# A change to a kernel

A Trainium2 kernel in raw Bass. Each change is traced through the code before it is run; then its result is given, and at the end why.

## The inputs

From the reference program:

~~~python
D_MODEL = 1024
BATCH = 1
SEQ = 1024
DEPTH = 1
CHUNK = 64
PLE_DIM = 256
EPS = 1e-6
A_HEADS = 4
A_DK = 128
A_DV = 128
A_WIDTH = A_HEADS * A_DV
B_HEADS = 8
B_HD = 64
B_WIDTH = B_HEADS * B_HD
B_LEFT_CHUNKS = 8
B_BAND = (B_LEFT_CHUNKS + 1) * CHUNK
MAX_REL = 128
N_REL = 2 * MAX_REL + 1
D_FF = ((8 * D_MODEL // 3 + 255) // 256) * 256
IN_SIZES = (A_HEADS * A_DK, A_HEADS * A_DK, A_WIDTH, A_WIDTH,
            B_WIDTH, B_WIDTH, B_WIDTH,
            D_MODEL, D_MODEL)
D_IN = sum(IN_SIZES)
DEPTH_2 = 2
N_A = max(1, DEPTH_2 // 2)
N_B = DEPTH_2 - N_A
D_RNN = 1280
RNN_BLOCKS = 10
RNN_BW = D_RNN // RNN_BLOCKS
CONV_WIDTH = 4
LRU_C = 8.0
N_HEADS = 8
QK_NOPE = 128
QK_ROPE = 64
V_DIM = 128
KV_RANK = 256
Q_RANK = 384
ROPE_THETA = 10000.0
Q_BLOCK = 128
ATTN_SCALE = (QK_NOPE + QK_ROPE) ** -0.5
_drawn_inputs = setup_inputs
def setup_inputs(seed=0):
    out = dict(first_inputs(seed))
    for name, value in second_inputs(seed + 1).items():
        if name != "x":
            out[name + "_2"] = value
    return out
def setup_inputs(seed=0):
    import zlib
    import numpy as np
    out = dict(_drawn_inputs(seed))
    spreads = {}
    factors = {'norm_mix_g': 6.799,
     'hgrn_onorm_g': 8.0,
     'attn_qnorm_g': 8.0,
     'attn_knorm_g': 8.0,
     'attn_rel_bias': 6.69,
     'norm_ffn_g': 6.873,
     'norm_ple_g': 8.0,
     'norm_a_2': 6.205,
     'b_rg_2': 8.0,
     'b_ig_2': 8.0,
     'norm_kv_2': 8.0,
     'kv_norm_2': 8.0,
     'norm_b_2': 8.0,
     'q_norm_2': 8.0,
     'final_norm_2': 2.838}
    for name, (base, spread) in spreads.items():
        noise = np.random.default_rng([zlib.crc32(name.encode()), seed]).standard_normal(out[name].shape)
        drawn = base * np.exp(spread * noise) if base else spread * noise
        out[name] = __import__('jax').numpy.asarray(drawn.astype(out[name].dtype))
    for name, factor in factors.items():
        out[name] = (out[name] * factor).astype(out[name].dtype)
    return out
~~~

## The kernel

This version passes the check below. Parts that the changes do not touch are left out, as marked.

~~~python
import numpy as np
from contextlib import ExitStack
import concourse.bass as bass
from concourse import mybir
F32 = mybir.dt.float32
F32R = mybir.dt.float32r
ACT = mybir.ActivationFunctionType
ALU = mybir.AluOpType
AX = mybir.AxisListType
P = 128
D = 1024
S = 1024
HALF = 512
EPS = 1e-6
DC = D // P
# ... lines 16 to 18 left out
D_FF = 2816
FF_GROUPS = (8, 8, 6)
# ... lines 21 to 25 left out
LEVELS = (64, 32, 16, 8, 4, 2, 1)
NT = S // P
G_MIX, G_FFN, G_PLE, G_A, G_KV, G_B, G_FIN = 0, 8, 16, 24, 32, 40, 48
V_ONORM, V_QN, V_KN = 56, 57, 58
V_CB, V_LAM, V_BR, V_BI, V_CW = 59, 69, 79, 89, 99
V_KVN, V_CQN, V_EPS, V_CFAR, V_ONE = 139, 141, 144, 145, 153
# ... lines 32 to 41 left out
STAGE = {}
_u = _t = 0
# ... lines 44 to 50 stand in the diff
def mla_fillers(n):
    H, r = n // 8, n % 8
    return [16 * (H // 2) + i for i in MLA_FILLERS[H % 2][r]] if H < 7 else []
K_UNIT = STAGE["uqr0"][0]
UNITS = LOADS - 10
MM_PER_UNIT = 16
GH = 2
CG = GH * P
# ... lines 59 to 73 left out
def source_of(u):
    for stage in ("za0", "za1"):
        u0, _, n, _, _ = STAGE[stage]
        if u0 <= u < u0 + n:
            return ZA_SOURCE[ZA_ORDER[(u - u0) // 2]] + GH * int(stage[2]) + (u - u0) % 2
    for stage in GATE_FIRST:
        u0, _, n, _, _ = STAGE[stage]
        if u0 <= u < u0 + n:
            return 12 + gate_unit(stage, u - u0)
    if FF_UNIT <= u < FF_UNIT + 2 * FF:
        return u + 8 * ff_group((u - FF_UNIT) // 2)[0]
    for g in range(3):
        u0, _, n, _, _ = STAGE[f"dn{g}"]
        if u0 <= u < u0 + n:
            return FF_UNIT + 2 * sum(FF_GROUPS[:g + 1]) + 8 * g + u - u0
    for stage, first in (("zqk", 0), ("zv", 8)):
        u0, _, n, _, _ = STAGE[stage]
        if u0 <= u < u0 + n:
            return first + u - u0
    return u
BAND_UNITS = 8
FF = D_FF // P
FF_UNIT = STAGE["gu"][0]
# ... lines 97 to 99 left out
FF_ORDER = [(0, 1), (0, 2), (0, 5), (0, 3), (0, 6), (1, 1), (1, 2), (0, 7), (1, 5), (0, 4), (1, 3), (1, 6), (1, 7), (1, 4)]
FF_ORDER += [(n, p) for n in range(2, FF) for p in PRODUCTS]
# ... lines 102 to 107 stand in the diff
    g = 0 if m < 8 else 1 if m < 16 else 2
    return g, m - 8 * g
def half_of(h):
    return slice(h * HALF, (h + 1) * HALF)
def items_of(eng, n, body, start=0):
    first = start // 2
# ... lines 114 to 127 left out
def await_at_least(eng, semaphore, count):
    if not isinstance(count, int) or count > 0:
        eng.wait_ge(semaphore, count)
def fused_kernel(nc, a):
    ctx = ExitStack()
    with ctx:
        def sem(name):
            return ctx.enter_context(nc.semaphore(name))
        BASE = (nc.sbuf_base + 31) // 32 * 32
        REG = 32768
        def at(name, shape, off, dt=F32):
            return nc.alloc_sbuf_tensor_at(name, shape, dt, offset=BASE + off)
        def R(r, kib=0):
            return r * REG + kib * 1024
        RING = R(5)
        w_staged = at("w_staged", [P, 2, 1024], RING)
        w_high = at("w_high", [P, 2, 1024], RING + 8192, F32R)
        w_low = at("w_low", [P, 2, 1024], RING + 16384, F32R)
        MISC = RING + 24576
        rstd = at("rstd", [P, S], MISC)
        sq = at("squares", [P, 2, S], MISC + 4096)
        acc = at("square_sum", [P, S], MISC + 12288)
# ... lines 150 to 153 left out
        derived = at("derived_vectors", [P, 80], MISC + 21504 + 640)
        stat = at("softmax_stats", [P, 16], MISC + 21504 + 960)
        def V(c, n=1):
            return vec[:, c:c + n]
# ... lines 158 to 160 left out
        def full(name, region, dt=F32, kib=0, chunks=8):
            return at(name, [P, chunks, S], R(region, kib), dt)
        def f32(t):
            return t.bitcast(F32)
        ps = ctx.enter_context(nc.psum_tensor("ps", [P, 8, HALF], F32))
# ... lines 166 to 200 left out
        x2 = full("x_mid", 2)
        blocks = {p: [at(f"h_ffn_{name}_{part}", [P, 4, HALF], R(r, k + 8 * i), F32R) for i, part in enumerate(("high", "low"))]
                  for p, name, r, k in ((1, "first_early", 0, 0), (2, "second_early", 0, 16), (5, "first_change", 1, 0), (3, "second_late", 1, 16),
                                        (6, "corner", 3, 0), (7, "late_change", 3, 16), (4, "corner_less_early", 4, 0))}
        raw_blocks = {p: at(f"h_ffn_{name}_raw", [P, 4, HALF], R(r, k + 8)) for p, name, r, k in
                      ((5, "first_change", 1, 0), (6, "corner", 3, 8), (7, "late_change", 3, 16), (4, "corner_less_early", 4, 0))}
        late_staged = at("w_staged_late", [P, 2, 1024], R(4, 16))
        slot_late = [at(f"w_{n}_late", [P, HALF], R(4, k), F32R) for n, k in (("high", 24), ("low", 26))]
        sums = at("weight_sums", [P, 2, HALF], R(4, 28))
# ... lines 210 to 222 stand in the diff
        yH, yL = full("rnn_y_high", 2, F32R, 0, RB), full("rnn_y_low", 3, F32R, 8, RB)
        conv = at("rnn_conv", [P, S], MISC + 4096)
        convH, convL = at("rnn_conv_high", [P, S], MISC + 8192, F32R), at("rnn_conv_low", [P, S], R(4, 16), F32R)
# ... lines 226 to 255 left out
        s_load = [sem(f"unit_loaded{j}") for j in range(2)]
        s_value_load = sem("value_columns_loaded")
        s_split = sem("unit_split")
        s_mm = sem("tile_done")
# ... lines 260 to 263 left out
        s_h = sem("chunk_high")
        s_l = sem("chunk_low")
# ... lines 266 to 269 left out
        s_wh = sem("unit_high")
# ... lines 271 to 273 left out
        s_vT, s_vt = sem("v_transposed"), sem("v_by_token")
# ... lines 275 to 280 left out
        s_hT, s_hTe = sem("keys_transposed"), sem("keys_by_token")
        s_hU, s_hst, s_hO, s_hOe = sem("state_update"), sem("state_new"), sem("hgrn_o"), sem("hgrn_o_read")
        s_h2, s_hn, s_hrstd, s_hw = sem("o_squared"), sem("o_summed"), sem("o_rstd"), sem("o_normed")
        s_hout, s_oh, s_ol = sem("o_gated"), sem("branch_high"), sem("branch_low")
# ... lines 285 to 291 stand in the diff
        s_wri, s_wrh, s_wrl = sem("gate_weights_loaded"), sem("gate_weights_high"), sem("gate_weights_low")
        s_ri, s_sg, s_ix, s_a, s_T, s_rs, s_rw = [sem(f"rnn_{n}") for n in ("products", "sigmoid", "ix", "a", "tanh", "sqrt", "chain")]
        s_yg, s_yh, s_yl = sem("rnn_y"), sem("rnn_y_high"), sem("rnn_y_low")
        s_xs5, s_xld5, s_cconst = sem("x_spilled_2"), sem("x_reloaded_2"), sem("mla_constants")
        s_c2, s_cs, s_crstd, s_cw, s_cwh, s_cwl = [sem(f"latent_{n}") for n in ("square", "sum", "rstd", "chain", "high", "low")]
# ... lines 297 to 299 left out
        s_krH, s_krL, s_qrH, s_qrL = [sem(f"{n}_rope_{part}") for n in "kq" for part in ("high", "low")]
        s_qnH = sem("nope_high")
        s_y7h, s_y7l = sem("mla_y_high"), sem("mla_y_low")
        class Continued:
            def __init__(self, semaphore, start):
                self.semaphore, self.start = semaphore, start
            def at(self, count):
                return self.semaphore, self.start + count
        weight_sum, weight_low = Continued(s_lD, 28), Continued(s_kb, 4)
        weight_high, copied = Continued(s_lE, 28), Continued(s_hOe, 16)
        product_done, result_read, result_scaled = Continued(s_hO, 16), Continued(s_lP, 36), Continued(s_lQ, 28)
        result_sum = Continued(s_hw, 8)
# ... lines 312 to 317 stand in the diff
        last_squares, last_sums = Continued(s_first_high, 1), Continued(s_first_low, 1)
        block = ctx.enter_context(nc.Block())
        def base(stage):
            u0, t0, n, T, C = STAGE[stage]
            return u0, t0, n * T, MM_PER_UNIT // (2 * T)
        def mm_count(stage, item, h):
            u0, _, _, inc = base(stage)
            return item * (2 * inc) + (MM_PER_UNIT * u0 + inc * (h + 1))
# ... lines 326 to 350 left out
        def weight_slot(k):
# ... lines 352 to 354 left out
            return [w[:, s // 2, s % 2 * HALF:s % 2 * HALF + HALF] for w in (w_high, w_low)]
        def act_scratch(m):
            return a["gates"][m] if m < 16 else a["x_spill_rnn"][:, m - 16]
# ... lines 358 to 363 stand in the diff
                u = 2 * i + j
                await_at_least(sp, s_split, u - 1)
                sp.dma_start(w_staged[:, j], a["weights"][bass.ds(u - shift, 1)].rearrange("u p n -> p (u n)")).then_inc(s_load[j], 16)
            def load_columns(u, unit, chunks, width, first, n, place, signal):
# ... lines 368 to 385 left out
            def load_unit(u):
                await_at_least(sp, s_split, u - 1)
                sp.dma_start(w_staged[:, u % 2], a["weights"][source_of(u)]).then_inc(s_load[u % 2], 16)
# ... lines 389 to 403 left out
            def load_pair(n):
                if n == 1:
                    sp.wait_ge(s_mm, MM_PER_UNIT * FF_UNIT)
                if n >= 2:
                    sp.wait_ge(*weight_low.at(product_index(n - 2, 4) + 1))
                for i in range(2):
                    u = FF_UNIT + 2 * n + i
                    if n == 0:
                        sp.wait_ge(s_split, u - 1)
                    sp.dma_start(staged(n, i), a["weights"][source_of(u)]).then_inc(pair_loaded[n % 2][i], 16)
            def store_act(m):
                sp.wait_ge(s_act, 2 * m + 2)
# ... lines 416 to 448 stand in the diff
            items_of(sp, K_UNIT + 20, lambda i, j: load(i, j, 2), K_UNIT + 12)
            items_of(sp, LOADS, lambda i, j: load(i, j, 10), K_UNIT + 20)
            for n, h in enumerate((1, 0)):
                for first, last in ((0, 2), (2, 4), (4, 6), (6, 7), (7, 8)):
                    sp.wait_ge(s_fin, DC * n + last)
                    sp.dma_start(a["outT"][:, first:last, half_of(h)], out_sb[:, first:last, half_of(h)]).then_inc(s_out, 16)
            sp.wait_ge(s_out, 10 * 16)
        @block.gpsimd
        def _(pool):
            def split_high(i, j, loads_elsewhere=0):
                u = 2 * i + j
                pool.wait_ge(s_load[j], (i + (1 - loads_elsewhere)) * 16)
                if not (isinstance(i, int) and i == 0):
                    pool.wait_ge(s_mm, (u - 1) * MM_PER_UNIT)
                nc.gpsimd.tensor_tensor(derived[0:1, 72:73], w_staged[0:1, j, 0:1], w_staged[0:1, j, 0:1], ALU.add)
                nc.gpsimd.tensor_copy(w_high[:, j], w_staged[:, j]).then_inc(s_wh, 1)
            def split_low(i, j):
                pool.wait_ge(s_wh, 2 * i + j + 1)
                nc.gpsimd.tensor_tensor(w_low[:, j], w_staged[:, j], f32(w_high[:, j]), ALU.subtract).then_inc(s_split, 1)
            def split(i, j, loads_elsewhere=0):
# ... lines 469 to 475 stand in the diff
            def level_difference(g, n):
# ... lines 477 to 481 left out
                size, part = LEVELS[n // 2], half_part(n % 2)
# ... lines 483 to 519 left out
            def weight_lowered(n, p):
                k = product_index(n, p)
                pool.wait_ge(*weight_high.at(k + 1))
                H, L = weight_slot(k)
# ... lines 524 to 560 left out
            for n in range(2, FF):
# ... lines 562 to 564 left out
                change_of_all(n)
                weight_lowered(n, 5)
# ... lines 567 to 580 stand in the diff
            items_of(pool, K_UNIT, split_late, u0 + 2)
            for u in range(K_UNIT, K_UNIT + 12):
                if (u - K_UNIT) % 3 == 2:
                    pool.wait_ge(s_value_load, 16 * ((u - K_UNIT) // 3 + 1))
                if u > K_UNIT and (u - K_UNIT) % 3 == 0:
                    pool.wait_ge(s_mm, MM_PER_UNIT * (u - 3) + MLA_COUNT[13])
                split_late(u // 2, u % 2)
            pool.wait_ge(s_mm, MM_PER_UNIT * (K_UNIT + 9) + MLA_COUNT[13])
# ... lines 589 to 601 left out
        def band_sum(p, e, inverse=0):
            c, j, _ = band.items[p]
# ... lines 604 to 625 left out
        def _(pe):
            def tile(stage, i, j, slot, width, column, chunks, rhs, first_wait=None, between=None, low_chunk=None):
                u0, t0, _, inc = base(stage)
                def bank_read(h):
                    await_at_least(pe, s_free[bank_of(stage, j, h)], use_of(stage, i, j))
                def chunk(h, n, c, r, low_r=None):
                    low_r = r if low_r is None else low_r
                    bank, tok = bank_of(stage, j, h), half_of(h)
                    wH = w_high[:, slot, c * width + column:c * width + column + P]
                    wL = w_low[:, slot, c * width + column:c * width + column + P]
# ... lines 636 to 660 left out
            def gemm(stage, rhs, ready, hook=None, chunk0=0, between_last=None, low_chunk=None):
                u0, t0, n, T, C = STAGE[stage]
                def unit(i, j, between=None):
                    pe.wait_ge(s_split, 2 * i + (j + u0 + 1))
                    first = isinstance(i, int) and i == 0 and j == 0
                    tile(stage, i, j, (u0 + j) % 2, P, 0, [(c, chunk0 + c) for c in range(C)], rhs, ready if first else None, between, low_chunk)
                    if first and hook:
                        hook()
                if between_last:
                    items_of(pe, n - 2, unit)
                    unit(n // 2 - 1, 0)
                    unit(n // 2 - 1, 1, between_last)
                else:
                    items_of(pe, n, unit)
# ... lines 675 to 908 left out
            def product(n, p):
# ... lines 910 to 919 left out
                for c in range(4):
# ... lines 921 to 924 left out
                    columns = slice(c * P, (c + 1) * P)
                    nc.tensor.matmul(ps[:, bank], wH[:, columns], H[:, c], start=c == 0, stop=False)
                    before_last = nc.tensor.matmul(ps[:, bank], wH[:, columns], L[:, c], start=False, stop=False)
                    last = nc.tensor.matmul(ps[:, bank], wL[:, columns], H[:, c], start=False, stop=c == 3)
                if p == 4:
                    before_last.then_inc(s_mm, 2 * MM_PER_UNIT)
                last.then_inc(product_done.semaphore, 1)
# ... lines 932 to 934 left out
            for n, p in FF_ORDER:
# ... lines 936 to 947 stand in the diff
                    pe.wait_ge(*ready)
                for u in range(n):
                    pe.wait_ge(s_split, u0 + u + 1)
# ... lines 951 to 957 left out
            def rnn_gates(n):
# ... lines 959 to 961 left out
                for g in range(2):
                    wH, wL = [w[:, g * P:(g + 1) * P] for w in (w_riH, w_riL)]
# ... lines 964 to 1001 left out
            def mla_matmuls(m, i_tile, pitch, chunks, column, high_low, h):
                bank, slot = mla_bank(m), i_tile % 2
                H, L = high_low
                for c in range(chunks):
                    wH = w_high[:, slot, c * pitch + column:c * pitch + column + P]
                    wL = w_low[:, slot, c * pitch + column:c * pitch + column + P]
# ... lines 1008 to 1135 left out
        def _(act):
            def split_x(q, x, H, gain, ready=None, squares=True, late=0, n=DC):
                def chunk(i, j):
                    m = 2 * i + j
                    if ready:
                        ready(i, j)
                    if squares:
                        await_at_least(act, s_l, m + (8 * q + late - 1))
                        last = nc.scalar.activation(sq[:, j], chunk_of(x, m), ACT.Square)
                    if H is not None:
                        last = nc.scalar.activation(chunk_of(H, m), chunk_of(x, m), ACT.Copy, scale=vec[:, bass.ds(m + gain, 1)])
                    last.then_inc(s_h, 1)
                items_of(act, n, chunk)
# ... lines 1149 to 1160 left out
            def updated(stage):
                return lambda i, j: act.wait_ge(s_free[bank_of(stage, j, 1)], use_of(stage, i, j) + 1)
# ... lines 1163 to 1356 left out
            def block_heightened(p, c, scale=1.0):
                H = blocks[p][0]
# ... lines 1359 to 1443 left out
            n = FF - 1
            weight_heightened(n, 3)
            first_copied(n)
            weight_heightened(n, 6)
# ... lines 1448 to 1470 stand in the diff
                act.wait_ge(s_free[bank_of("pleg", j, 1)], use_of("pleg", i, j) + 1)
                nc.scalar.activation(tmp[:], tmp[:], ACT.Sigmoid).then_inc(s_sig, 1)
                act.wait_ge(s_pz, m + 1)
                await_at_least(act, s_l, m + (8 * 3 - 1))
                nc.scalar.activation(sq[:, j], chunk_of(x2, m), ACT.Square)
                nc.scalar.activation(chunk_of(h4H, m), chunk_of(x2, m), ACT.Copy, scale=vec[:, bass.ds(m + G_A, 1)]).then_inc(s_h, 1)
                act.dma_start(chunk_of(a["x_spill_rnn"], m), chunk_of(x2, m)).then_inc(s_xs3, 16)
# ... lines 1478 to 1630 left out
        def _(dve):
            def low_of(L, source, H):
                return nc.vector.tensor_tensor(L, source, f32(H), ALU.subtract)
            def split_x(q, x, H, L, gain, before=None, squares=True, late=0, n=DC):
                def chunk(i, j):
                    m = 2 * i + j
                    if before:
                        before(i, j)
                    if q == 0 and isinstance(i, int) and m == 0:
                        for h in range(2):
                            dve.wait_ge(*((s_first_high, 1) if h == 0 else (s_h, 1)))
                            nc.vector.scalar_tensor_tensor(out=L[:, 0, half_of(h)], in0=x[:, 0, half_of(h)], scalar=V(gain), in1=f32(H[:, 0, half_of(h)]),
                                                           op0=ALU.mult, op1=ALU.subtract).then_inc(s_first_low if h == 0 else s_l, 1)
                        return
                    dve.wait_ge(s_h, m + (8 * q + 1))
                    if squares:
                        if isinstance(i, int) and m == 0:
                            last = nc.vector.tensor_copy(acc[:], sq[:, j])
                        else:
                            dve.wait_ge(s_l, m + (8 * q + late))
                            last = nc.vector.tensor_tensor(acc[:], acc[:], sq[:, j], ALU.add)
                    if H is not None:
                        last = nc.vector.scalar_tensor_tensor(out=chunk_of(L, m), in0=chunk_of(x, m), scalar=vec[:, bass.ds(m + gain, 1)],
                                                              in1=f32(chunk_of(H, m)), op0=ALU.mult, op1=ALU.subtract)
                    last.then_inc(s_l, 1)
                items_of(dve, n, chunk)
# ... lines 1657 to 1668 left out
            def add_to(stage, x):
                def one(i, j):
                    for h in range(2):
                        xm = chunk_of(x, 2 * i + j)[..., half_of(h)]
                        read(stage, i, j, h, lambda p: nc.vector.tensor_tensor(xm, p, xm, ALU.add))
                return one
# ... lines 1675 to 1968 left out
            def block_lowered(p, c, scale=1.0):
                H, L = blocks[p]
# ... lines 1971 to 1983 left out
            for m in range(DC):
                c, early, late = m % 4, half_of(0), half_of(1)
# ... lines 1986 to 1997 left out
                else:
                    scaled_difference(blocks[2][1][:, c], x2[:, m, early], gain(m), f32(blocks[2][0][:, c]))
                    second = scaled_difference(blocks[3][1][:, c], x2[:, m, late], gain(m), f32(blocks[3][0][:, c]))
# ... lines 2001 to 2022 left out
            def ff_pair(n):
# ... lines 2024 to 2040 left out
                dve.wait_ge(s_silu, 2 * n + 2)
                if n:
                    dve.wait_ge(*act_stored.at(16 * n))
                nc.vector.tensor_tensor(tmp[:, half_of(1)], gate_late, up_late, ALU.mult).then_inc(s_act, 1)
            def ff_pair_early(n):
                gate_early = gate_sq[:, half_of(0)]
                result(n, 4, up_early, first_copy)
# ... lines 2048 to 2058 stand in the diff
                result(0, 2, gate_early, first_copy)
                for c in range(4):
                    block_lowered(4, c)
                dve.wait_ge(*copied.at(2))
# ... lines 2063 to 2077 left out
                nc.vector.tensor_tensor(tmp[:, half_of(1)], gate_late, up_late, ALU.mult).then_inc(s_act, 1)
                dve.wait_ge(*result_sum.at(3))
                nc.vector.tensor_tensor(tmp[:, half_of(0)], gate_early, up_early, ALU.mult).then_inc(s_act, 1)
            def last_pair(n):
                gate_early, gate_late = gate_sq[:, half_of(0)], gate_sq[:, half_of(1)]
                dve.wait_ge(s_act, 2 * n)
                dve.wait_ge(*copied.at(2 * n + 1))
                result(n, 2, gate_early, first_copy)
# ... lines 2086 to 2103 stand in the diff
                rescaled(up_early, 0).then_inc(result_sum.semaphore, 1)
                dve.wait_ge(*result_scaled.at(3 * n + 3))
                dve.wait_ge(s_silu, 2 * n + 2)
                dve.wait_ge(*act_stored.at(16 * n))
                nc.vector.tensor_tensor(tmp[:, half_of(1)], gate_late, up_late, ALU.mult).then_inc(s_act, 1)
                dve.wait_ge(*result_sum.at(3 * n + 3))
                nc.vector.tensor_tensor(tmp[:, half_of(0)], gate_early, up_early, ALU.mult).then_inc(s_act, 1)
            first_pair()
            for n in range(1, FF - 1):
# ... lines 2113 to 2127 stand in the diff
                for h in range(2):
                    read("proj", t // 2, t % 2, h, lambda p: nc.vector.tensor_copy(proj[:, t, half_of(h)], p))
# ... lines 2130 to 2262 left out
            def mla_read(m):
# ... lines 2264 to 2277 left out
                elif i in (2, 4, 12, 13, 6, 7, 14, 15):
                    h = {2: 0, 4: 1, 12: 0, 13: 1, 6: 0, 7: 1, 14: 0, 15: 1}[i]
                    H, L = (q_nopeH, q_nopeL) if i in (2, 4, 12, 13) else (k_nopeH, k_nopeL)
# ... lines 2281 to 2403 left out
    uq = x["w_uq_2"][0]
# ... lines 2405 to 2472 left out
~~~

## The check

Each version is built for the chip and then run in the instruction-level simulator with its race detector on. The run must end, and the outputs must be finite and agree with the reference within bounds. A version can fail by a data race, a semaphore race, a deadlock, NaN or inf, wrong values, a read of memory that it has not written, or a refusal by the build. The simulator fills memory that was never written with NaN and refuses most reads of bytes that still belong to an earlier tile. The race detector takes semaphore waits and drains, with what follows from them, as order. Queue order serves between TensorE's matmuls and transposes, except in the row-tile case below; on another engine it does not order a compute instruction's write after an earlier compute instruction's read, whatever the distance. It also counts as data races, when nothing orders them, two engines on one PSUM bank and 32-partition quadrant, reads included; two matmuls from different row tiles of one tiling mode into one bank and quadrant; and two Pool instructions in which different Q7 cores both read or both write the same 16 partitions, the cores being counted from each operand's start partition. A wait on an engine's compute instruction covers its earlier compute instructions. Most reads of SBUF or PSUM bytes last written under another tensor's name are refused, padding included.

## Change 1, to the kernel above

~~~diff
--- before.py
+++ after.py
@@ -44,7 +44,7 @@
 for _name, _n, _T, _C in STREAM:
     STAGE[_name] = (_u, _t, _n, _T, _C)
     _u += _n
-    _t += 0 if _name[:2] in ("uq", "uk", "gu") else _n * _T
+    _t += 0 if _name[:2] in ("uq", "uk", "gu", "dn") else _n * _T
 LOADS = _u
 MLA_COUNT = {0: 8, 1: 16, 2: 20, 4: 24, 6: 26, 7: 28, 8: 30, 9: 32, 10: 34, 11: 36, 12: 40, 13: 44, 14: 46, 15: 48}
 MLA_FILLERS = {0: ((), (12,), (13,), (14,), (15,), (), (), ()), 1: ((16,), (17, 18), (19, 20), (21, 22), (23,), (24,), (25, 26), (27,))}
@@ -102,6 +102,25 @@
 PRODUCT_INDEX = {item: k for k, item in enumerate(FF_ORDER)}
 def product_index(n, p):
     return PRODUCT_INDEX[n, p]
+DOWN_STEPS = (1, 2, 6, 5, 7, 3, 4)
+DOWN_CHUNKS = (4, 4, 3)
+BLOCKS = 7 * len(DOWN_CHUNKS)
+BLOCK_PLACE = (0, 1, 2, 0, 1, 2, 0, 2, 0, 1, 2, 0, 1, 2, 1, 2, 0, 1, 2, 0, 1)
+def down_index(g, s, q):
+    return 7 * FF + 28 * g + 4 * s + q
+def down_bank(g, s, q):
+    return 4 * ((g + s + 1) % 2) + q
+def block_before(b):
+    return max((e for e in range(b) if BLOCK_PLACE[e] == BLOCK_PLACE[b]), default=None)
+def block_freed(b):
+    e = block_before(b)
+    return product_index(FF - 1, (5, 3, 6)[BLOCK_PLACE[b]]) if e is None else down_index(e // 7, e % 7, 3)
+def block_is_late(b):
+    e = block_before(b)
+    return e is not None and e == b - 2
+def down_target(s, q):
+    return {0: (q, 0), 1: (q, 0), 2: (q, 1), 3: (q + 4, 1), 4: (q + 4, 1), 5: (q, 1), 6: (q + 4, 0)}[s]
+HALVES_READY = (1, 4, 5, 6)
 def product_bank(n, p):
     return PRODUCT_BANKS[product_index(n, p) % 6]
 def ff_group(m):
@@ -210,13 +229,16 @@
         first_sums, corner_terms_sb = at("weight_sums_first", [P, 2, HALF], MISC + 16384), at("corner_terms", [P, 2, HALF], R(4, 28))
         gate_sq, first_copy, up_late = sq[:, 0], sq[:, 1, 0:HALF], sq[:, 1, HALF:S]
         up_early = acc[:, 0:HALF]
-        act_groups = [[full(f"act{g}_{part}", r, F32R, 0, n) for part, r in (("high", rh), ("low", rl))]
-                      for g, (n, rh, rl) in enumerate(((8, 1, 0), (8, 4, 3), (6, 1, 0)))]
-        act_raw = [full(f"act{g}_raw", r, F32, 0, n) for g, (n, r) in enumerate(((8, 0), (8, 3), (6, 0)))]
+        act_raw = full("act_raw", 0)
+        block_places = [[at(f"act_block{k}_{part}", [P, 4, HALF], R(r, kib + 8 * i), F32R) for i, part in enumerate(("high", "low"))]
+                        for k, (r, kib) in enumerate(((1, 0), (1, 16), (3, 0)))]
+        act_corner = at("act_corner", [P, 4, HALF], R(3, 16))
+        units_early, units_late = at("down_units_early", [P, 2, 1024], R(3, 24)), at("down_units_late", [P, 4, 1024], R(4, 16))
+        row_sums, row_changes = at("down_row_sums", [P, 4, HALF], R(4, 0)), at("down_row_changes", [P, 4, HALF], R(4, 8))
         h2H, h2L = full("h_ple_high", 3, F32R), full("h_ple_low", 4, F32R)
         proj = full("ple_proj", 0)
-        p_in = full("p_in", 1, F32, 24, 2)
-        pH, pL = full("p_high", 0, F32R, 24, 2), full("p_low", 1, F32R, 24, 2)
+        p_in = full("p_in", 0, F32, 0, 2)
+        pH, pL = full("p_high", 0, F32R, 24, 2), full("p_low", 1, F32R, 0, 2)
         h4H, h4L = full("h_rnn_high", 0, F32R), full("h_rnn_low", 1, F32R)
         xb = full("rnn_in", 2, F32, 0, RB)
         rgate = full("rnn_gate", 3, F32, 8, RB)
@@ -285,7 +307,8 @@
         s_gin = [sem(f"gates_in{j}") for j in range(2)]
         s_mg, s_mgh, s_mgl = sem("merged"), sem("merged_high"), sem("merged_low")
         s_x2 = sem("x_mid_loaded_then_p")
-        s_silu, s_act, s_acth, s_actl = sem("silu"), sem("act"), sem("act_high"), sem("act_low")
+        s_silu, s_act = sem("silu"), sem("act")
+        s_psq, s_psum = sem("ple_half_squared"), sem("ple_half_summed")
         s_ph, s_pl, s_sig, s_pc, s_pz = [sem(f"ple_{n}") for n in ("high", "low", "sigmoid", "product", "added")]
         s_xs3 = sem("x_spilled")
         s_rg, s_cv, s_ch, s_cl = sem("rnn_gate_silu"), sem("conv_chain"), sem("conv_high"), sem("conv_low")
@@ -312,6 +335,7 @@
         act_stored, pair_loaded = Continued(s_hm, 16), [s_load, s_gin]
         block_raw, block_high, block_low, corner_term = Continued(s_hst, 14), Continued(s_h2, 16), Continued(s_hout, 8), Continued(s_iTe, 8)
         output_read = Continued(s_l, 52)
+        row_sum, units_loaded = Continued(s_hw, 8 + 3 * FF), [Continued(t, 8) for t in (s_vT, s_vt, s_hT, s_hTe)]
         squares_lowered, latent_added = Continued(s_ha, 12), Continued(s_hscan, 2)
         s_out, s_fin = sem("out_stored"), sem("out_ready")
         s_first_high, s_first_low = sem("first_half_high"), sem("first_half_low")
@@ -358,6 +382,39 @@
         def act_loaded(m):
             g, r = ff_group(m)
             return (s_xe if r % 2 == 0 else s_x)[r // 2], 16 * (2 + g)
+        def down_unit(m):
+            return w_staged[:, m] if m < 2 else units_early[:, m - 2] if m < 4 else units_late[:, m - 4]
+        def down_unit_loaded(g, m):
+            if m < 2:
+                return s_load[m], 8 * FF_UNIT + 16 * (FF // 2 + g + 1)
+            if m < 4:
+                return s_gin[m - 2], 64 + 16 * (FF // 2 + g + 1)
+            return units_loaded[m - 4].at(16 * (g + 1))
+        def down_weights(g, s, q):
+            width, p = DOWN_CHUNKS[g] * P, DOWN_STEPS[s]
+            if p in (5, 6):
+                return (row_sums if p == 5 else row_changes)[:, q, 0:width]
+            first = 0 if p in (1, 7) else width
+            return down_unit(q if p in (1, 2, 3) else q + 4)[:, first:first + width]
+        def down_slot(g, s, q):
+            place = slice(q % 2 * HALF, q % 2 * HALF + DOWN_CHUNKS[g] * P)
+            return [w[:, q // 2, place] for w in (w_high, w_low)]
+        def act_block(g, second, late):
+            kh = DOWN_CHUNKS[g]
+            return act_raw[:, second * kh:(second + 1) * kh, half_of(late)]
+        def corner_block_of(g):
+            return act_corner[:, 0:DOWN_CHUNKS[g]]
+        def block_source(b):
+            g, p = b // 7, DOWN_STEPS[b % 7]
+            return corner_block_of(g) if p == 6 else act_block(g, *{1: (0, 0), 2: (1, 0), 5: (0, 0), 7: (0, 1), 3: (1, 1), 4: (1, 0)}[p])
+        def block_split(b):
+            return [t[:, 0:DOWN_CHUNKS[b // 7]] for t in block_places[BLOCK_PLACE[b]]]
+        def block_changed(g, which):
+            return block_raw.at(20 + 4 * g + {"change": 1, "corner": 2, "late": 3, "less": 4}[which])
+        def down_read(g, s, q):
+            return result_read.at(5 * FF + 28 * g + 4 * s + q + 1)
+        def half_place(i):
+            return sq[:, i // 2 % 2, half_of(i % 2)]
         @block.sync
         def _(sp):
             def load(i, j, shift=0):
@@ -416,33 +473,44 @@
                 sp.dma_start(act_scratch(m), tmp[:]).then_inc(act_stored.semaphore, 16)
             def load_act(m):
                 g, r = ff_group(m)
-                sp.wait_ge(*act_stored.at(16 * (m + 1)))
+                sp.wait_ge(*act_stored.at(16 * (m + 1 if g < 2 else FF)))
                 if g:
-                    sp.wait_ge(s_acth, m - 8 + 1)
-                sp.dma_start(act_raw[g][:, r], act_scratch(m)).then_inc(act_loaded(m)[0], 16)
+                    sp.wait_ge(*block_low.at(17 + 7 * (g - 1) + (5 if r < 4 else 7)))
+                else:
+                    sp.wait_ge(*product_done.at(product_index(FF - 1, 1 if r < 4 else 2) + 1))
+                sp.dma_start(act_raw[:, r], act_scratch(m)).then_inc(act_loaded(m)[0], 16)
+            def load_down_unit(g, m):
+                if g:
+                    sp.wait_ge(*weight_low.at(down_index(g - 1, 5 if m < 4 else 6, m % 4) + 1))
+                elif m < 2:
+                    sp.wait_ge(*weight_low.at(product_index(FF - 2, 4) + 1))
+                elif m < 4:
+                    sp.wait_ge(*product_done.at(product_index(FF - 1, 7) + 1))
+                else:
+                    sp.wait_ge(*weight_low.at(product_index(FF - 1, 4) + 1))
+                    sp.wait_ge(*product_done.at(product_index(FF - 1, 5) + 1))
+                u = STAGE["dn0"][0] + 8 * g + m
+                sp.dma_start(down_unit(m), a["weights"][source_of(u)]).then_inc(down_unit_loaded(g, m)[0], 16)
             load_pair(0)
             load_pair(1)
             for n in range(FF - 2):
                 load_pair(n + 2)
                 store_act(n)
             u0 = STAGE["dn0"][0]
-            sp.wait_ge(*weight_low.at(product_index(FF - 2, 4) + 1))
-            for u in (u0, u0 + 1):
-                sp.dma_start(w_staged[:, u % 2], a["weights"][source_of(u)]).then_inc(s_load[u % 2], 16)
-            sp.wait_ge(*product_done.at(product_index(FF - 1, 2) + 1))
+            for m in range(2):
+                load_down_unit(0, m)
             for m in range(8):
                 load_act(m)
             store_act(FF - 2)
-            sp.wait_ge(*product_done.at(7 * FF))
-            for m in range(8, 16):
-                load_act(m)
+            for m in range(2, 8):
+                load_down_unit(0, m)
             store_act(FF - 1)
-            for u in range(u0 + 2, u0 + 24):
-                load_unit(u)
-                if u == u0 + 9:
-                    sp.wait_ge(s_mm, MM_PER_UNIT * (u0 + 8))
-                    for m in range(16, FF):
-                        load_act(m)
+            for g in range(1, 3):
+                for r in range(FF_GROUPS[g]):
+                    load_act(8 * g + r)
+                for m in range(8):
+                    load_down_unit(g, m)
+            sp.wait_ge(*weight_low.at(down_index(2, 5, 1) + 1))
             items_of(sp, K_UNIT, load, u0 + 24)
             for p in range(4):
                 load_mla_pair(p)
@@ -469,7 +537,7 @@
                 split_high(i, j, loads_elsewhere)
                 split_low(i, j)
             def split_late(i, j):
-                split(i, j, FF // 2)
+                split(i, j, FF // 2 + 9)
             merge0 = STAGE["merge"][0]
             def split_unit(u):
                 split(u // 2, u % 2)
@@ -567,14 +635,38 @@
                 changed_in_place(n)
                 for p in (3, 6, 7, 4):
                     weight_lowered(n, p)
-            nc.gpsimd.tensor_tensor(derived[0:1, 72:73], V(V_ONE)[0:1], V(V_ONE)[0:1], ALU.add).then_inc(s_wh, 2 * FF)
-            pool.wait_ge(s_wh, FF_UNIT + 2 * FF)
-            nc.gpsimd.tensor_tensor(derived[0:1, 72:73], V(V_ONE)[0:1], V(V_ONE)[0:1], ALU.add).then_inc(s_split, 2 * FF)
-            pool.wait_ge(s_split, FF_UNIT + 2 * FF)
-            u0 = STAGE["dn0"][0]
+            def down_lowered(g, s, q):
+                k = down_index(g, s, q)
+                pool.wait_ge(*weight_high.at(k + 1))
+                H, L = down_slot(g, s, q)
+                nc.gpsimd.tensor_tensor(L, down_weights(g, s, q), f32(H), ALU.subtract).then_inc(weight_low.semaphore, 1)
+            def row_changed(g, q):
+                pool.wait_ge(*row_sum.at(4 * g + q + 1))
+                nc.gpsimd.tensor_tensor(down_weights(g, 2, q), down_weights(g, 0, q), down_weights(g, 3, q), ALU.subtract).then_inc(weight_sum.semaphore, 1)
+            def second_row_changed(g, q):
+                nc.gpsimd.tensor_tensor(down_weights(g, 4, q), down_weights(g, 4, q), down_weights(g, 0, q), ALU.subtract).then_inc(weight_sum.semaphore, 1)
+            def first_row_changed(g, q):
+                pool.wait_ge(*weight_low.at(down_index(g, 1, q) + 1))
+                pool.wait_ge(*weight_sum.at(4 * FF + 12 * g + q + 1))
+                nc.gpsimd.tensor_tensor(down_weights(g, 5, q), down_weights(g, 5, q), down_weights(g, 2, q), ALU.add).then_inc(weight_sum.semaphore, 1)
+            for g in range(3):
+                for s in range(7):
+                    for q in range(4):
+                        down_lowered(g, s, q)
+                        if s == 1:
+                            row_changed(g, q)
+                        if s == 2:
+                            second_row_changed(g, q)
+                        if s == 3:
+                            first_row_changed(g, q)
+            nc.gpsimd.tensor_tensor(derived[0:1, 72:73], V(V_ONE)[0:1], V(V_ONE)[0:1], ALU.add).then_inc(s_wh, 2 * FF + 24)
+            pool.wait_ge(s_wh, FF_UNIT + 2 * FF + 24)
+            nc.gpsimd.tensor_tensor(derived[0:1, 72:73], V(V_ONE)[0:1], V(V_ONE)[0:1], ALU.add).then_inc(s_split, 2 * FF + 24)
+            pool.wait_ge(s_split, FF_UNIT + 2 * FF + 24)
+            u0 = STAGE["proj"][0]
             for u in (u0, u0 + 1):
-                pool.wait_ge(s_load[u % 2], 16 * (u // 2 + 1 - FF // 2))
-                pool.wait_ge(*product_done.at(7 * FF - 2 + 2 * (u - u0)))
+                pool.wait_ge(s_load[u % 2], 16 * (u // 2 + 1 - FF // 2 - 9))
+                pool.wait_ge(*product_done.at(down_index(2, 6, 1 + 2 * (u - u0)) + 1))
                 nc.gpsimd.tensor_copy(w_high[:, u % 2], w_staged[:, u % 2]).then_inc(s_wh, 1)
                 pool.wait_ge(s_wh, u + 1)
                 nc.gpsimd.tensor_tensor(w_low[:, u % 2], w_staged[:, u % 2], f32(w_high[:, u % 2]), ALU.subtract).then_inc(s_split, 1)
@@ -936,12 +1028,33 @@
                 product(n, p)
                 if (n, p) == (1, 2):
                     norm(1, 1)()
-            pe.wait_ge(*result_read.at(5 * (FF - 1) + 3))
-            def last_results_read():
-                pe.wait_ge(*result_read.at(5 * FF))
+            def down_product(g, s, q):
+                k, b, r = down_index(g, s, q), 7 * g + s, 28 * g + 4 * s + q
+                bank, chunks = down_bank(g, s, q), DOWN_CHUNKS[g]
+                pe.wait_ge(*weight_low.at(k + 1))
+                if q == 0:
+                    pe.wait_ge(*block_low.at(17 + b + 1))
+                if r == 3:
+                    pe.wait_ge(*copied.at(2 * FF))
+                elif 2 <= r < 8:
+                    pe.wait_ge(*result_read.at(5 * (FF - 1) + {2: 1, 4: 2, 5: 3, 6: 4, 7: 5}[r]))
+                elif r >= 8:
+                    pe.wait_ge(*result_read.at(5 * FF + r - 7))
+                (wH, wL), (H, L) = down_slot(g, s, q), block_split(b)
+                added = s in (2, 4, 5, 6)
+                for c in range(chunks):
+                    columns = slice(c * P, (c + 1) * P)
+                    nc.tensor.matmul(ps[:, bank], wH[:, columns], H[:, c], start=not added and c == 0, stop=False, skip_group_check=added)
+                    before_last = nc.tensor.matmul(ps[:, bank], wH[:, columns], L[:, c], start=False, stop=False, skip_group_check=added)
+                    last = nc.tensor.matmul(ps[:, bank], wL[:, columns], H[:, c], start=False, stop=c == chunks - 1, skip_group_check=added)
+                if s == 6:
+                    before_last.then_inc(s_mm, 2 * MM_PER_UNIT)
+                last.then_inc(product_done.semaphore, 1)
             for g in range(3):
-                pairs0 = sum(FF_GROUPS[:g])
-                gemm(f"dn{g}", act_groups[g], lambda r, p0=pairs0: (s_actl, p0 + r + 1), last_results_read if g == 0 else None)
+                for s in range(7):
+                    for q in range(4):
+                        down_product(g, s, q)
+            pe.wait_ge(*down_read(2, 5, 3))
             def wide(stage, rhs, ready, after_second=None):
                 u0, t0, n, T, C = STAGE[stage]
                 if ready:
@@ -1448,23 +1561,61 @@
             weight_heightened(n, 7)
             up_copied(n)
             weight_heightened(n, 4)
+            def block_high_of(b):
+                g, s = b // 7, b % 7
+                act.wait_ge(*product_done.at(block_freed(b) + 1))
+                if s < 2:
+                    for r in range(s * DOWN_CHUNKS[g], (s + 1) * DOWN_CHUNKS[g]):
+                        act.wait_ge(*act_loaded(8 * g + r))
+                elif s != 5:
+                    act.wait_ge(*block_changed(g, {2: "corner", 3: "change", 4: "late", 6: "less"}[s]))
+                nc.scalar.activation(block_split(b)[0], block_source(b), ACT.Copy).then_inc(block_high.semaphore, 1)
+            def unit_heightened(g, s, q):
+                k = down_index(g, s, q)
+                act.wait_ge(*product_done.at(k - 3))
+                if s in (0, 6):
+                    act.wait_ge(*down_unit_loaded(g, q if s == 0 else q + 4))
+                elif s == 3:
+                    act.wait_ge(*row_sum.at(4 * g + q + 1))
+                elif s != 1:
+                    act.wait_ge(*weight_sum.at(4 * FF + 12 * g + {2: 0, 4: 4, 5: 8}[s] + q + 1))
+                nc.scalar.activation(down_slot(g, s, q)[0], down_weights(g, s, q), ACT.Copy).then_inc(weight_high.semaphore, 1)
+            def half_squared(s, q):
+                i = 4 * HALVES_READY.index(s) + q
+                m, late = down_target(s, q)
+                act.wait_ge(*down_read(2, s, q))
+                await_at_least(act, s_psum, i - 3)
+                nc.scalar.activation(half_place(i), x2[:, m, half_of(late)], ACT.Square).then_inc(s_psq, 1)
+                if s >= 5:
+                    nc.scalar.activation(h2H[:, m], x2[:, m], ACT.Copy, scale=V(G_PLE + m)).then_inc(s_h, 1)
+            block_high_of(0)
             gate_silu(n, 0)
-            def act_high(m):
-                g, r = ff_group(m)
-                act.wait_ge(*act_loaded(m))
-                nc.scalar.activation(act_groups[g][0][:, r], act_raw[g][:, r], ACT.Copy).then_inc(s_acth, 1)
-            act.wait_ge(*product_done.at(product_index(n, 3) + 1))
-            for m in range(6):
-                act_high(m)
+            unit_heightened(0, 0, 0)
+            unit_heightened(0, 0, 1)
+            block_high_of(1)
             gate_silu(n, 1)
-            for m in range(6, FF):
-                act_high(m)
-            act.wait_ge(s_mm, mm_count("dn1", 7, 1))
-            act.dma_start(p_in[:], a["pT"]).then_inc(s_x2, 16)
-            act.wait_ge(s_x2, 32)
-            for c in range(2):
-                nc.scalar.activation(pH[:, c], p_in[:, c], ACT.Copy).then_inc(s_ph, 1)
-            split_x(2, x2, h2H, G_PLE, updated("dn2"))
+            unit_heightened(0, 0, 2)
+            unit_heightened(0, 0, 3)
+            for t in range(BLOCKS):
+                s, squares = t % 7, t >= BLOCKS - 7 and t % 7 in HALVES_READY
+                if t + 2 < BLOCKS and not block_is_late(t + 2):
+                    block_high_of(t + 2)
+                if t == BLOCKS - 2:
+                    act.wait_ge(*block_low.at(17 + BLOCKS - 2))
+                    act.dma_start(p_in[:], a["pT"]).then_inc(s_x2, 16)
+                if t == BLOCKS - 1:
+                    act.wait_ge(s_x2, 32)
+                    for c in range(2):
+                        nc.scalar.activation(pH[:, c], p_in[:, c], ACT.Copy).then_inc(s_ph, 1)
+                for q in range(4):
+                    if t + 1 < BLOCKS:
+                        unit_heightened((t + 1) // 7, (t + 1) % 7, q)
+                    if squares and q:
+                        half_squared(s, q - 1)
+                if squares:
+                    half_squared(s, 3)
+                if t + 2 < BLOCKS and block_is_late(t + 2):
+                    block_high_of(t + 2)
             norm_rstd(2)
             def ple(i, j):
                 m = 2 * i + j
@@ -2048,11 +2199,51 @@
                 rescaled(up_early, 0).then_inc(result_sum.semaphore, 1)
                 dve.wait_ge(*result_sum.at(3 * n + 3))
                 nc.vector.tensor_tensor(tmp[:, half_of(0)], gate_early, up_early, ALU.mult).then_inc(s_act, 1)
-            def act_low(m):
-                g, r = ff_group(m)
-                H, L = act_groups[g]
-                dve.wait_ge(s_acth, m + 1)
-                low_of(L[:, r], act_raw[g][:, r], H[:, r]).then_inc(s_actl, 1)
+            def block_low_of(b):
+                dve.wait_ge(*block_high.at(16 + b + 1))
+                H, L = block_split(b)
+                low_of(L, block_source(b), H).then_inc(block_low.semaphore, 1)
+            def blocks_changed(b):
+                g, s = b // 7, b % 7
+                if s == 0:
+                    nc.vector.tensor_tensor(act_block(g, 0, 0), act_block(g, 0, 1), act_block(g, 0, 0), ALU.subtract).then_inc(block_raw.semaphore, 1)
+                elif s == 1:
+                    dve.wait_ge(*block_changed(g, "change"))
+                    if g == 0:
+                        dve.wait_ge(*product_done.at(product_index(FF - 1, 7) + 1))
+                    nc.vector.tensor_tensor(corner_block_of(g), act_block(g, 0, 0), act_block(g, 1, 1), ALU.subtract).then_inc(block_raw.semaphore, 1)
+                    nc.vector.tensor_tensor(act_block(g, 0, 1), act_block(g, 0, 1), act_block(g, 1, 1), ALU.subtract).then_inc(block_raw.semaphore, 1)
+                elif s == 2:
+                    dve.wait_ge(*block_changed(g, "corner"))
+                    nc.vector.tensor_tensor(act_block(g, 1, 0), act_block(g, 1, 0), corner_block_of(g), ALU.add).then_inc(block_raw.semaphore, 1)
+            def rows_summed(g, q):
+                if g:
+                    dve.wait_ge(*weight_low.at(down_index(g - 1, 3, q) + 1))
+                else:
+                    dve.wait_ge(*product_done.at(7 * FF))
+                dve.wait_ge(*down_unit_loaded(g, q + 4))
+                nc.vector.tensor_tensor(down_weights(g, 3, q), down_weights(g, 4, q), down_weights(g, 6, q), ALU.add).then_inc(row_sum.semaphore, 1)
+            def down_added(g, s, q):
+                m, late = down_target(s, q)
+                x = x2[:, m, half_of(late)]
+                dve.wait_ge(*product_done.at(down_index(g, s, q) + 1))
+                if s in (1, 4):
+                    dve.wait_ge(*down_read(g, s - 1, q))
+                nc.vector.tensor_tensor(x, ps[:, down_bank(g, s, q)], x, ALU.add).then_inc(result_read.semaphore, 1)
+            def half_summed(s, q):
+                i = 4 * HALVES_READY.index(s) + q
+                m, late = down_target(s, q)
+                total = acc[:, half_of(late)]
+                dve.wait_ge(s_psq, i + 1)
+                if i in (0, 4):
+                    nc.vector.tensor_copy(total, half_place(i)).then_inc(s_psum, 1)
+                else:
+                    dve.wait_ge(s_psum, i)
+                    nc.vector.tensor_tensor(total, total, half_place(i), ALU.add).then_inc(s_psum, 1)
+                if s >= 5:
+                    dve.wait_ge(s_h, 16 + m + 1)
+                    nc.vector.scalar_tensor_tensor(out=h2L[:, m], in0=x2[:, m], scalar=V(G_PLE + m), in1=f32(h2H[:, m]),
+                                                   op0=ALU.mult, op1=ALU.subtract).then_inc(s_l, 1)
             def first_pair():
                 gate_early, gate_late = gate_sq[:, half_of(0)], gate_sq[:, half_of(1)]
                 dve.wait_ge(*copied.at(1))
@@ -2086,18 +2277,13 @@
                 rescaled(gate_early, 0).then_inc(result_scaled.semaphore, 1)
                 dve.wait_ge(*copied.at(2 * n + 2))
                 result(n, 3, gate_late, up_late)
-                act_low(0)
-                act_low(1)
                 result(n, 6, first_copy, first_copy)
                 summed(gate_late, gate_late, first_copy)
                 dve.wait_ge(*result_sum.at(3 * n + 1))
                 rescaled(gate_late, 1).then_inc(result_scaled.semaphore, 1)
-                act_low(2)
+                block_low_of(0)
                 result(n, 7, first_copy, first_copy)
-                act_low(3)
                 result(n, 4, up_early, first_copy)
-                for m in range(4, 8):
-                    act_low(m)
                 summed(up_late, up_late, first_copy)
                 dve.wait_ge(*result_sum.at(3 * n + 2))
                 rescaled(up_late, 1).then_inc(result_scaled.semaphore, 1)
@@ -2113,15 +2299,31 @@
                 ff_pair(n)
                 ff_pair_early(n)
             last_pair(FF - 1)
-            for g in range(2):
-                for m in range(DC):
-                    add_to(f"dn{g}", x2)(m // 2, m % 2)
-                    if m < FF_GROUPS[g + 1]:
-                        act_low(8 * (g + 1) + m)
-            for c in range(2):
-                dve.wait_ge(s_ph, c + 1)
-                low_of(pL[:, c], p_in[:, c], pH[:, c]).then_inc(s_pl, 1)
-            split_x(2, x2, h2H, h2L, G_PLE, add_to("dn2", x2))
+            blocks_changed(0)
+            block_low_of(1)
+            blocks_changed(1)
+            for t in range(BLOCKS):
+                g, s = t // 7, t % 7
+                if s == 0:
+                    for q in range(4):
+                        rows_summed(g, q)
+                if t + 2 < BLOCKS and not block_is_late(t + 2):
+                    block_low_of(t + 2)
+                    blocks_changed(t + 2)
+                if t == BLOCKS - 1:
+                    dve.wait_ge(*product_done.at(down_index(2, 5, 3) + 1))
+                    for c in range(2):
+                        dve.wait_ge(s_ph, c + 1)
+                        low_of(pL[:, c], p_in[:, c], pH[:, c]).then_inc(s_pl, 1)
+                for q in range(4):
+                    down_added(g, s, q)
+                    if g == 2 and s in HALVES_READY and q:
+                        half_summed(s, q - 1)
+                if g == 2 and s in HALVES_READY:
+                    half_summed(s, 3)
+                if t + 2 < BLOCKS and block_is_late(t + 2):
+                    block_low_of(t + 2)
+                    blocks_changed(t + 2)
             for t in range(DC):
                 if t == 6:
                     dve.wait_ge(s_mm, mm_count("proj", 7, 1))
~~~

### Trace

1. Hunks in order.
   - `_t` no longer counts "dn" tiles.
   - New index maps: `down_index`, `down_bank`, `BLOCK_PLACE`, `block_is_late`, `down_target`.
   - Memory: `act_raw` (R0), three `block_places`, `act_corner`, `units_early`, `units_late`, `row_sums`, `row_changes`; `p_in` and `p_low` move.
   - Semaphores: `s_psq`, `s_psum`; `row_sum` and `units_loaded` continue older counters; `s_acth` and `s_actl` go.
   - SP: `load_act` with new waits, `load_down_unit`.
   - Pool: `down_lowered`, three row sums, counter jumps of 2*FF+24, `split_late` offset +9.
   - PE: `down_product` replaces `gemm("dn*")`.
   - ACT: `block_high_of`, `unit_heightened`, `half_squared`.
   - DVE: `block_low_of`, `blocks_changed`, `rows_summed`, `down_added`, `half_summed`.

2. Is the algebra right? Call the weight quarters A11, A12 (unit q) and A21, A22 (unit q+4), and the activation quarters B.
   - `row_sums` = A21+A22 = S1. `row_changes` = A11-S1 = -S2. p7's weight becomes A21-A11 = -S3. p3's becomes A12-S2 = S4.
   - Activations: `act_block(g,0,0)` = B12-B11 = T1. The corner is T1-B22 = -T2. The late one is B12-B22 = -T3. The last is B21-T2 = -T4.
   - Signs cancel in p6 and p7. p4 gives -A22·T4, which C21 needs. For g=2, width 384 and kh=3 index the same quarters.
   The values close.

3. PSUM. For g=0, `down_bank` gives s=0 banks 4-7, s=1 banks 0-3, s=2 banks 4-7 again with no start flag. So P1, then P1+P6 (s=2), +P7 (s=4), +P4 (s=6) build on 4+q, and P5 then P5+P3 on q. `down_target` adds P1 and P2 to (q, early), U2 and P5+P3 to (q, late), P5 and U3 to (q+4, late), U3+P4 to (q+4, early): the four Winograd outputs. The Trainium skill's PSUM page says a matmul without the first flag adds where the bit is set, and DVE reads leave the bits alone. For r>=8, `result_read.at(5 * FF + r - 7)` means read r-8 is done, the same bank two steps earlier. r<8 depends on `PRODUCT_BANKS`, left out.

4. Weight slots. `unit_heightened` waits `product_done.at(k - 3)`, that is, product k-4 done, the same q. For k=154 this frees product 150. The removed line's count 7*FF-2=152 for slots 0,1 agrees with 150 and 151 being their last users; `weight_slot` itself is left out.

5. Load counts. `s_load` holds FF_UNIT/2 + 11 pair loads + 3 down loads; proj's first load makes +15. The wait is u//2+1-11-9 with u = FF_UNIT+68: +34+1-20 = +15. `s_mm` gains 12 products × 32 = 384 = 24×16. The bases 64 and 8 of `s_gin` and `units_loaded` rest on left-out lines.

6. Overwrites of `act_raw`. For g=1, r<4 waits 17+5 lows: p1, p5, p7 (b=0,3,4) are in. r>=4 waits 17+7: b=1,5,6 are in. `p_in` at R(0,0) waits for low of b=18, the last use of chunks 0 and 1. `p_low` at R(1,0) sits on place 0, whose last user is b=19, and DVE waits `down_index(2, 5, 3) + 1`. These close.

7. `h2H`/`h2L`. Chunks 0-3 are written after `down_read(2,5,q)`, past place 2's last user b=18 and past the row buffers. Chunk 4+q of `h2L` is exactly unit q+4's 4 KiB, written after product (2,6,q), which waited for Pool's low. `s_h` is awaited at 16+m+1 in the order m=0..7, and `s_l` gets eight increments.

8. `acc` and `sq`. i=0 copies the early half, i=4 the late; 8-11 add late, 12-15 add early, each after `s_psum` i. `half_place` has four places and ACT waits for i-3. Closed.

9. DVE in-place x2. s=1 and s=4 wait for the preceding read. s=5 reuses s=2's half: its product waited for the read of s=3, covering s=2. Closed.

10. DVE in-place activations: does each change wait for the earlier DVE readers of the bytes it overwrites?
    - s=1: `dve.wait_ge(*block_changed(g, "change"))` covers the change's read of `act_block(g,0,1)`.
    - s=2: the wait for "corner" covers `block_low_of` of s=1, which read `act_block(g,1,0)`.
    - s=0 has no wait at all: `nc.vector.tensor_tensor(act_block(g, 0, 0), act_block(g, 0, 1), act_block(g, 0, 0), ALU.subtract)`.
    Its bytes are the source that `low_of(L, block_source(b), H)` reads for b with s=0.

11. First trip, b=0. `block_low_of(0)` runs inside `last_pair`. After it come `dve.wait_ge(*result_sum.at(3 * n + 2))` and `at(3 * n + 3)`, whose increments come from DVE instructions such as `rescaled(up_early, 0)` issued after that low. A wait covers earlier instructions, so b=0 is ordered.

12. Next trip, b=7. `BLOCK_PLACE[7]`=2, and its predecessor is 5 = 7-2, so it is late. At t=5, after `half_summed` is skipped (g=0), the queue gets `block_low_of(7)`: wait `block_high.at(24)`, then the subtract reading `act_block(1,0,0)`, incrementing `block_low`. Directly behind comes `blocks_changed(7)` with s=0: no wait, writing `act_block(1,0,0)`. The `block_high` wait precedes the read, so it orders ACT's read only. `block_low` for b=7 is not awaited by DVE.

13. Could something else order that pair? Under the check, queue order on DVE does not order a write after an earlier read, whatever the distance, and here the two are adjacent. The Trainium skill's VectorE page calls the per-op DRAIN a start-to-start gap and not a visibility fence, so it is no awaited drain either. b=14 (place 1, predecessor 12, also late) repeats the pattern at t=12.

14. Deadlock, briefly. Late blocks are raised after the next step's weights on ACT, and lowered after the current reads on DVE; loads for g=1 need lows up to b=6, none of which needs g=1 data. No cycle appears.

15. Weighing. The arithmetic, PSUM accumulation and visible counts hold. The unordered write over the source of low b=7 (again b=14) occurs on every schedule and precedes anything in later stages. The forecast is that the race detector reports DVE's in-place change of `act_raw` against its own preceding read.

Verdict before the run: it fails with a data race (chance of passing: 12 in 100).

### Result

The version passed the check. It also gave the right result on a Trainium2 chip.

## Why change 1 passed

A near version failed with a data race:

~~~text
RaceCondition: Single-core race (core 0)
READ(x_mid_112) without proper synchronization with prior op WRITE(x_mid_112) which is DVE instruction #1026, but this READ is only synchronized with DVE instructions through #1018.
Prior Instruction I-19155 : DVE TensorTensor wait:S[hgrn_o]>=171 out=[dt.float32@x_mid_112_set:[[8192, 128], [1, 512]]] in=[dt.float32@ps_set+2048:[[4096, 128], [1, 512]], dt.float32@x_mid_112_set:[[8192, 128], [1, 512]]] op=AluOpType.add  update:S[level_placed]++1
[cut]
~~~

From that version to this one:

~~~diff
--- before.py
+++ after.py
@@ -1042,9 +1042,10 @@
                     pe.wait_ge(*result_read.at(5 * FF + r - 7))
                 (wH, wL), (H, L) = down_slot(g, s, q), block_split(b)
+                added = s in (2, 4, 5, 6)
                 for c in range(chunks):
                     columns = slice(c * P, (c + 1) * P)
-                    nc.tensor.matmul(ps[:, bank], wH[:, columns], H[:, c], start=s in (0, 1, 3) and c == 0, stop=False)
-                    before_last = nc.tensor.matmul(ps[:, bank], wH[:, columns], L[:, c], start=False, stop=False)
-                    last = nc.tensor.matmul(ps[:, bank], wL[:, columns], H[:, c], start=False, stop=c == chunks - 1)
+                    nc.tensor.matmul(ps[:, bank], wH[:, columns], H[:, c], start=not added and c == 0, stop=False, skip_group_check=added)
+                    before_last = nc.tensor.matmul(ps[:, bank], wH[:, columns], L[:, c], start=False, stop=False, skip_group_check=added)
+                    last = nc.tensor.matmul(ps[:, bank], wL[:, columns], H[:, c], start=False, stop=c == chunks - 1, skip_group_check=added)
                 if s == 6:
                     before_last.then_inc(s_mm, 2 * MM_PER_UNIT)
@@ -2227,4 +2228,6 @@
                 x = x2[:, m, half_of(late)]
                 dve.wait_ge(*product_done.at(down_index(g, s, q) + 1))
+                if s in (1, 4):
+                    dve.wait_ge(*down_read(g, s - 1, q))
                 nc.vector.tensor_tensor(x, ps[:, down_bank(g, s, q)], x, ALU.add).then_inc(result_read.semaphore, 1)
             def half_summed(s, q):
~~~

The easiest break is DVE adding into `x2` twice in close succession. `down_target` sends s=0 and s=1 to (q, early), and s=3 and s=4 to (q+4, late). The later add reads what the earlier one wrote. Its product gives no order: from r=8 on PE waits `result_read.at(5 * FF + r - 7)`, read r-8, which for s=4 is s=2 and for s=1 in groups 1 and 2 is the previous group's s=6. In group 0, the reported case, s=1 has r=4 to 7 and takes the branch `2 <= r < 8`, which waits only for reads of the last gate and up pair. The line that closes it is `dve.wait_ge(*down_read(g, s - 1, q))` under `if s in (1, 4):`.

The near version lacked it. The matmul lines differ too, but their start flags fall on the same steps and `skip_group_check=added` adds no wait. The message's wait `hgrn_o]>=171` is 16 + 154 + 1, so the write is `down_added(0, 0, 0)`, from bank 4. Counting back from #1026 gives the change of (1,0), a low, four row sums, the late change, then the corner at #1018. The last DVE self-wait was thus `block_changed(g, "corner")`. The reader's own line is cut; in the printed code the next read of those bytes is the s=1, q=0 add. The rule, from the message, is that same-engine queue order does not order a read after a write; the VectorE page says likewise.

The s=2/s=5 pair needs no such wait: product s=5 waits for read s=3, which follows s=2.

The trace in hindsight. Step 15's forecast and the verdict went wrong. The code reading in step 12 is right: for b=7 and b=14, `blocks_changed` with s=0 follows `block_low_of` with no wait and overwrites its source `act_block(g, 0, 0)`. The finding that this must be reported was not right: the run raised nothing. Why is not shown. Likely the writer's own in-place read of the same bytes is the access the detector compares with; that is an inference, and the pass disagrees with the check's stated rule on a write after an earlier read.

Step 13, which led to that forecast, quoted the check's rule correctly but drew little support from the VectorE page. Its DRAIN warning concerns a read after a write; the same page says the next op waits for the pipe to empty after the last input is consumed, though one not held may start earlier. The trace took a RAW warning as evidence on a WAR pair, and step 15 then forecast a report from it.

Step 9 reached the real risk and closed it correctly, too briefly to show why the product waits do not serve s=1 and s=4.

To carry over. When one VectorE instruction adds into bytes another VectorE instruction just wrote, find the completion wait between them, and check whether the product's own bank wait already covers it. Keep that read-after-write case apart from an in-place overwrite of bytes the engine only read.
